# Kernel start-up: schedule of the first transposes, conversions and statistics, and finer-grained load, split and hand-off of the first weight strip

A Trainium2 kernel in raw Bass, reviewed for correctness before it was run.

## The reference

~~~python
import jax
import jax.numpy as jnp
from jax import lax
import numpy as np
D_MODEL = 1024
BATCH = 1
SEQ = 512
DEPTH = 2
PLE_DIM = 256
HEAD_DIM = 64
CHUNK = 128
A_HEADS = 4
A_WIDTH = A_HEADS * HEAD_DIM
B_HEADS = 6
B_WIDTH = B_HEADS * HEAD_DIM
RET_THETA = 10000.0
C_HEADS = 6
C_KV_HEADS = 2
C_GROUP = C_HEADS // C_KV_HEADS
C_WIDTH = C_HEADS * HEAD_DIM
C_KV_WIDTH = C_KV_HEADS * HEAD_DIM
WINDOW = 128
ROPE_THETA = 500000.0
ROPE_DIM = HEAD_DIM // 4
MIX_WIDTH = A_WIDTH + B_WIDTH + C_WIDTH
IN_SIZES = (A_WIDTH, A_WIDTH, B_WIDTH, B_WIDTH, B_WIDTH, B_WIDTH, C_WIDTH, C_KV_WIDTH, C_KV_WIDTH)
IN_WIDTH = 2 * A_WIDTH + 4 * B_WIDTH + C_WIDTH + 2 * C_KV_WIDTH
D_FF = ((8 * D_MODEL + 3 * 256 - 1) // (3 * 256)) * 256
EPS = 1e-6
NEG_INF = -1e30
kernel_name = 'hymba_style_gmlp_retention_swa_hybrid'
def rms_norm(x, w):
    xf = x.astype(jnp.float32)
    y = xf * lax.rsqrt(jnp.mean(xf * xf, axis=-1, keepdims=True) + EPS)
    return (y * w.astype(jnp.float32)).astype(x.dtype)
def head_norm(x):
    xf = x.astype(jnp.float32)
    mu = jnp.mean(xf, axis=-1, keepdims=True)
    var = jnp.mean(jnp.square(xf - mu), axis=-1, keepdims=True)
    return (xf - mu) * lax.rsqrt(var + EPS)
def rope(x, rot_dim, theta):
    s = x.shape[1]
    half = rot_dim // 2
    inv = 1.0 / (theta ** (jnp.arange(half, dtype=jnp.float32) / half))
    ang = jnp.arange(s, dtype=jnp.float32)[:, None] * inv[None, :]
    cos = jnp.cos(ang)[None, :, None, :]
    sin = jnp.sin(ang)[None, :, None, :]
    xr = x[..., :rot_dim].astype(jnp.float32)
    x1, x2 = xr[..., :half], xr[..., half:]
    rot = jnp.concatenate([x1 * cos - x2 * sin, x2 * cos + x1 * sin], axis=-1).astype(x.dtype)
    return jnp.concatenate([rot, x[..., rot_dim:]], axis=-1)
def split_cols(t, sizes):
    out, start = [], 0
    for s in sizes:
        out.append(t[..., start:start + s])
        start += s
    return out
def gmlp_mixer(u, v, ln_w, ln_b, w_s, b_s):
    b, s, _ = u.shape
    nc = s // CHUNK
    u = jax.nn.gelu(u)
    v = jax.nn.gelu(v)
    vn = head_norm(v.reshape(b, s, A_HEADS, HEAD_DIM)).reshape(b, s, A_WIDTH)
    vn = (vn * ln_w.astype(jnp.float32) + ln_b.astype(jnp.float32)).astype(v.dtype)
    vc = vn.reshape(b, nc, CHUNK, A_HEADS, HEAD_DIM)
    causal = jnp.tril(jnp.ones((CHUNK, CHUNK), dtype=bool))
    ws = jnp.where(causal[None], w_s, 0.0)
    mixed = jnp.einsum('hts,bcshd->bcthd', ws, vc) + b_s.T[None, None, :, :, None]
    return u * mixed.reshape(b, s, A_WIDTH)
def retention_mixer(q, k, v, g, gn_w):
    b, s, _ = q.shape
    nc = s // CHUNK
    f32 = jnp.float32
    q = rope(q.reshape(b, s, B_HEADS, HEAD_DIM), HEAD_DIM, RET_THETA).astype(f32)
    k = rope(k.reshape(b, s, B_HEADS, HEAD_DIM), HEAD_DIM, RET_THETA).astype(f32) * (HEAD_DIM ** -0.5)
    v = v.reshape(b, s, B_HEADS, HEAD_DIM).astype(f32)
    gamma = 1.0 - 2.0 ** (-5.0 - jnp.arange(B_HEADS, dtype=f32))
    log_g = jnp.log(gamma)
    idx = jnp.arange(CHUNK, dtype=f32)
    diff = idx[:, None] - idx[None, :]
    d_intra = jnp.where(diff[None] >= 0,
                        jnp.exp(jnp.maximum(diff, 0.0)[None] * log_g[:, None, None]), 0.0)
    d_to_end = jnp.exp((CHUNK - 1 - idx)[:, None] * log_g[None, :])
    d_from_start = jnp.exp((idx + 1.0)[:, None] * log_g[None, :])
    d_chunk = jnp.exp(CHUNK * log_g)
    qc = q.reshape(b, nc, CHUNK, B_HEADS, HEAD_DIM)
    kc = k.reshape(b, nc, CHUNK, B_HEADS, HEAD_DIM)
    vc = v.reshape(b, nc, CHUNK, B_HEADS, HEAD_DIM)
    sc = jnp.einsum('bcthd,bcshd->bchts', qc, kc) * d_intra[None, None]
    o_intra = jnp.einsum('bchts,bcshe->bcthe', sc, vc)
    kv = jnp.einsum('bcshd,sh,bcshe->bchde', kc, d_to_end, vc)
    def step(state, kv_c):
        return state * d_chunk[None, :, None, None] + kv_c, state
    init = jnp.zeros((b, B_HEADS, HEAD_DIM, HEAD_DIM), f32)
    _, prev = lax.scan(step, init, jnp.moveaxis(kv, 1, 0))
    prev = jnp.moveaxis(prev, 0, 1)
    o_cross = jnp.einsum('bcthd,bchde->bcthe', qc, prev) * d_from_start[None, None, :, :, None]
    o = (o_intra + o_cross).reshape(b, s, B_HEADS, HEAD_DIM)
    o = head_norm(o).reshape(b, s, B_WIDTH) * gn_w.astype(f32)
    return (jax.nn.silu(g.astype(f32)) * o).astype(g.dtype)
def swa_sink_mixer(q, k, v, sinks):
    b, s, _ = q.shape
    nc = s // CHUNK
    q = rope(q.reshape(b, s, C_HEADS, HEAD_DIM), ROPE_DIM, ROPE_THETA)
    k = rope(k.reshape(b, s, C_KV_HEADS, HEAD_DIM), ROPE_DIM, ROPE_THETA)
    v = v.reshape(b, s, C_KV_HEADS, HEAD_DIM)
    qb = q.reshape(b, nc, CHUNK, C_KV_HEADS, C_GROUP, HEAD_DIM)
    def banded(t):
        tb = t.reshape(b, nc, CHUNK, C_KV_HEADS, HEAD_DIM)
        prev = jnp.pad(tb[:, :-1], ((0, 0), (1, 0), (0, 0), (0, 0), (0, 0)))
        return jnp.concatenate([prev, tb], axis=2)
    kb, vb = banded(k), banded(v)
    sc = jnp.einsum('bcqhgd,bckhd->bchgqk', qb, kb).astype(jnp.float32) * (HEAD_DIM ** -0.5)
    qpos = jnp.arange(CHUNK)[:, None] + CHUNK
    kpos = jnp.arange(2 * CHUNK)[None, :]
    rel = qpos - kpos
    in_window = (rel >= 0) & (rel < WINDOW)
    first_pad = (jnp.arange(nc)[:, None, None] == 0) & (kpos < CHUNK)[None]
    mask = in_window[None] & ~first_pad
    sc = jnp.where(mask[None, :, None, None], sc, NEG_INF)
    sink = jnp.broadcast_to(sinks.astype(jnp.float32).reshape(1, 1, C_KV_HEADS, C_GROUP, 1, 1),
                            sc.shape[:-1] + (1,))
    probs = jax.nn.softmax(jnp.concatenate([sc, sink], axis=-1), axis=-1)[..., :-1]
    o = jnp.einsum('bchgqk,bckhd->bcqhgd', probs.astype(vb.dtype), vb)
    return o.reshape(b, s, C_WIDTH)
def setup_inputs(seed: int = 0) -> dict:
    key = jax.random.key(seed)
    ks = jax.random.split(key, 19)
    f32 = jnp.float32
    def nrm(k, shape, scale):
        return jax.random.normal(k, shape, f32) * scale
    def gain(k, shape):
        return 1.0 + 0.1 * jax.random.normal(k, shape, f32)
    return {
        'x': nrm(ks[0], (BATCH, SEQ, D_MODEL), 1.0),
        'p': nrm(ks[1], (DEPTH, BATCH, SEQ, PLE_DIM), 1.0),
        'norm_mix_pre': gain(ks[2], (DEPTH, D_MODEL)),
        'w_in': nrm(ks[3], (DEPTH, D_MODEL, IN_WIDTH), D_MODEL ** -0.5),
        'gmlp_ln_w': gain(ks[4], (DEPTH, A_WIDTH)),
        'gmlp_ln_b': nrm(ks[5], (DEPTH, A_WIDTH), 0.02),
        'gmlp_ws': nrm(ks[6], (DEPTH, A_HEADS, CHUNK, CHUNK), CHUNK ** -0.5),
        'gmlp_bs': 1.0 + nrm(ks[7], (DEPTH, A_HEADS, CHUNK), 0.1),
        'ret_gn_w': gain(ks[8], (DEPTH, B_WIDTH)),
        'attn_sinks': nrm(ks[9], (DEPTH, C_HEADS), 0.5),
        'w_out': nrm(ks[10], (DEPTH, MIX_WIDTH, D_MODEL), MIX_WIDTH ** -0.5),
        'norm_mix_post': gain(ks[11], (DEPTH, D_MODEL)),
        'norm_ffn_pre': gain(ks[12], (DEPTH, D_MODEL)),
        'w_ffn_in': nrm(ks[13], (DEPTH, D_MODEL, 2 * D_FF), D_MODEL ** -0.5),
        'w_ffn_out': nrm(ks[14], (DEPTH, D_FF, D_MODEL), D_FF ** -0.5),
        'norm_ffn_post': gain(ks[15], (DEPTH, D_MODEL)),
        'w_ple_gate': nrm(ks[16], (DEPTH, D_MODEL, D_MODEL), D_MODEL ** -0.5),
        'w_ple_proj': nrm(ks[17], (DEPTH, PLE_DIM, D_MODEL), PLE_DIM ** -0.5),
        'ple_norm': gain(ks[18], (DEPTH, D_MODEL)),
    }
def reference(x, p, norm_mix_pre, w_in, gmlp_ln_w, gmlp_ln_b, gmlp_ws, gmlp_bs, ret_gn_w,
              attn_sinks, w_out, norm_mix_post, norm_ffn_pre, w_ffn_in, w_ffn_out,
              norm_ffn_post, w_ple_gate, w_ple_proj, ple_norm):
    for i in range(DEPTH):
        h = rms_norm(x, norm_mix_pre[i])
        proj = h @ w_in[i]
        a_u, a_v, b_q, b_k, b_v, b_g, c_q, c_k, c_v = split_cols(proj, IN_SIZES)
        y_a = gmlp_mixer(a_u, a_v, gmlp_ln_w[i], gmlp_ln_b[i], gmlp_ws[i], gmlp_bs[i])
        y_b = retention_mixer(b_q, b_k, b_v, b_g, ret_gn_w[i])
        y_c = swa_sink_mixer(c_q, c_k, c_v, attn_sinks[i])
        mix = jnp.concatenate([y_a, y_b, y_c], axis=-1) @ w_out[i]
        x = x + rms_norm(mix, norm_mix_post[i])
        h = rms_norm(x, norm_ffn_pre[i])
        gate, up = split_cols(h @ w_ffn_in[i], (D_FF, D_FF))
        f = (jax.nn.silu(gate) * up) @ w_ffn_out[i]
        x = x + rms_norm(f, norm_ffn_post[i])
        ple = rms_norm(p[i] @ w_ple_proj[i], ple_norm[i])
        x = x + jax.nn.sigmoid(x @ w_ple_gate[i]) * ple
    return x
_drawn_inputs = setup_inputs
def setup_inputs(seed=0):
    import zlib
    import numpy as np
    out = dict(_drawn_inputs(seed))
    spreads = {}
    factors = {'gmlp_ln_b': 6.022, 'attn_sinks': 3.251}
    for name, (base, spread) in spreads.items():
        noise = np.random.default_rng([zlib.crc32(name.encode()), seed]).standard_normal(out[name].shape)
        drawn = base * np.exp(spread * noise) if base else spread * noise
        out[name] = jnp.asarray(drawn.astype(out[name].dtype))
    for name, factor in factors.items():
        out[name] = (out[name] * factor).astype(out[name].dtype)
    return out
~~~

## The kernel before

This version passed the check below.

Parts that the change does not touch are left out, as marked.

~~~python
import numpy as np
import concourse.bass as bass
from concourse import mybir
F32 = mybir.dt.float32
F32R = mybir.dt.float32r
BF16 = mybir.dt.bfloat16
I32 = mybir.dt.int32
ALU = mybir.AluOpType
ACT = mybir.ActivationFunctionType
AX = mybir.AxisListType
P = 128
D = 1024
S = 512
TILES = S // P
KD = D // P
HD = 64
A_HEADS = 4
B_HEADS = 6
C_HEADS = 6
BW = B_HEADS * HD
AW = A_HEADS * HD
FF = 2816
FCH = FF // P
PLE = 256
EPS = 1e-6
NEG = -1e30
SLOTS = 3
RAWS = 3
PIECE = 1024
GROUPS = {
# ... lines 31 to 38 left out
GNAMES = list(GROUPS)
# ... lines 40 to 50 left out
STRIPS = plan_strips()
NS = len(STRIPS)
SIDX = {s: i for i, s in enumerate(STRIPS)}
# ... lines 54 to 71 left out
def plan_schedule(depth):
# ... lines 73 to 76 left out
    layer = 0
    def add(*e, lay=None):
        ev.append((layer if lay is None else lay, e))
    def mm(strip, m, lay=None):
        add("mm", strip, m, lay=lay)
    def close(strip):
        add("conv", SIDX[strip] + SLOTS)
    def tail(pair, renew, after):
        lay = layer + (after == "mix")
        for m in range(TILES):
            mm(pair[0], m)
            if m >= 1:
                add(*renew, m - 1)
            if m >= 2 and after != "mix":
                add("T", after, m - 2, lay=lay)
            if m >= 1 and after == "ffn":
                add("pre", after, m - 1, lay=lay)
            if m == TILES - 1:
                close(pair[0])
            mm(pair[1], m)
            if m >= 1 and after == "mix" and lay < depth:
                add("T", after, m - 1, lay=lay)
                if m < TILES - 1:
                    add("pre", after, m - 1, lay=lay)
    for m, stage in ((0, "T"), (0, "conv"), (1, "T"), (0, "pre")):
        add("conv", 0) if stage == "conv" else add(stage, "mix", m)
    for layer in range(depth):
        if layer == 0:
            mm(ins[0], 0)
            add("T", "mix", 2)
            add("conv", 1)
            add("pre", "mix", 1)
            mm(ins[0], 1)
            add("T", "mix", 3)
            add("conv", 2)
            add("pre", "mix", 2)
            mm(ins[0], 2)
            add("pre", "mix", 3)
            mm(ins[1], 0)
            mm(ins[1], 1)
            mm(ins[0], 3)
            close(ins[0])
        at = plan_mixers()
        u = 4
        for s in ins[1:]:
            for m in range(TILES):
                if u >= 6:
                    mm(s, m)
                for e in at.pop(u, ()):
                    add(*e)
                u += 1
            close(s)
        mm(o[0], 0)
        for e in at.pop(52):
            add(*e)
        mm(o[1], 0)
        for e in at.pop(53):
            add(*e)
# ... lines 135 to 144 left out
        close(o[1])
        tail(o[2:], ("post", "mix"), "ffn")
        add("post", "mix", 3)
        close(o[3])
        mm(f[0], 0)
        add("T", "ffn", 2)
        add("pre", "ffn", 3)
        mm(f[1], 0)
        add("T", "ffn", 3)
# ... lines 154 to 180 left out
        for s in g[:2]:
            for m in range(TILES):
                mm(s, m)
            close(s)
        tail(g[2:], ("gated",), "mix")
        nxt = layer + 1
        if nxt < depth:
# ... lines 188 to 190 left out
            mm(ins[0], 1, nxt)
            add("T", "mix", 3, lay=nxt)
            add("pre", "mix", 2, lay=nxt)
            add("pre", "mix", 3, lay=nxt)
            mm(ins[0], 2, nxt)
            mm(ins[1], 0, nxt)
            mm(ins[1], 1, nxt)
            mm(ins[0], 3, nxt)
            add("conv", SIDX[ins[0]] + SLOTS, lay=nxt)
        else:
            add("gated", 3)
    return ev
ACT_EVAC = ["ckv", "cq", "bv", "a", "bg"]
DVE_EVAC = ["bk", "bq"]
POSTS = ["mix", "ffn", "ple"]
TSTAGES = ["mix", "ffn", "gate"]
# ... lines 207 to 224 left out
TABLE_COLS = {}
# ... lines 226 to 230 left out
TABLE_W = _at
def build_trunk(nc, depth, x_in, p_t, pre_mix, w_in, ln_w, ln_b, ws_t, bs_t, gn_w, sinks, w_out,
                post_mix, pre_ffn, w_ffn_in, w_ffn_out, post_ffn, w_gate, w_ple, ple_norm,
                table, later, out):
    KB = 1024
    BASE = (nc.sbuf_base + 31) // 32 * 32
# ... lines 237 to 242 left out
    mid_lo = place("mid_lo", [P, FCH, S], F32R, 92)
    raw = [place(f"raw{i}", [P, PIECE], F32, 136 + 4 * i) for i in range(RAWS)]
    w_hi = [place(f"w_hi{i}", [P, 2 * PIECE], F32R, 148 + 8 * i) for i in range(SLOTS)]
    w_lo = [place(f"w_lo{i}", [P, 2 * PIECE], F32R, 172 + 8 * i) for i in range(SLOTS)]
# ... lines 247 to 321 left out
    rvt = small(6)
    s_v, s_o, v_shift, v_sum = ([decay[:, m, i, :] for m in range(TILES)] for i in range(4))
    gmu = small(4)
    gvar = small(4)
    gvt = small(4)
    gr = [small(4) for _ in range(2)]
    banks = [nc.alloc_psum_tensor(f"bank{i}", [P, 512], F32) for i in range(8)]
    sems = {}
    def sem(name):
        sems[name] = nc.alloc_semaphore(name)
        return sems[name]
    x_loaded = [sem(f"x_loaded{m}") for m in range(TILES)]
    raw_loaded = [sem(f"raw_loaded{i}") for i in range(RAWS)]
    table_loaded = sem("table_loaded")
    ident_loaded = sem("ident_loaded")
    consts_loaded = sem("consts_loaded")
    params_loaded = sem("params_loaded")
    ws_loaded = sem("ws_loaded")
    post_w_loaded = sem("post_w_loaded")
    pre_w_loaded = sem("pre_w_loaded")
    mix_col_loaded = sem("mix_col_loaded")
    ple_w_loaded = sem("ple_w_loaded")
    p_loaded = sem("p_loaded")
    stored = sem("stored")
    hi_ready = sem("hi_ready")
    lo_ready = sem("lo_ready")
    mm_done = sem("mm_done")
    x_T = sem("x_T")
    h_hi_ready = sem("h_hi_ready")
    h_lo_ready = sem("h_lo_ready")
    post_sq = sem("post_sq")
    post_r = sem("post_r")
    x_new = sem("x_new")
    ple_ready = sem("ple_ready")
    pre_sq = sem("pre_sq")
    pre_r = sem("pre_r")
    xn_ready = sem("xn_ready")
    evac_act = sem("evac_act")
    evac_dve = sem("evac_dve")
    ck_roped = sem("ck_roped")
    cq_roped = sem("cq_roped")
    b_roped = sem("b_roped")
    v_summed = sem("v_summed")
    v_ready = sem("v_ready")
    state_zero = sem("state_zero")
    swa_T = sem("swa_T")
    swa_cT = sem("swa_cT")
    swa_cur = sem("swa_cur")
    swa_S = sem("swa_S")
# ... lines 371 to 414 left out
    schedule = plan_schedule(depth)
    order_mm = {(layer, *e[1:]): i for i, (layer, e) in enumerate(
        [entry for entry in schedule if entry[1][0] == "mm"])}
    last_use = {layer * NS + SIDX[strip]: i for (layer, strip, _), i in order_mm.items()}
# ... lines 419 to 452 left out
    def pieces(g):
        layer, (kind, name, i) = g // NS, STRIPS[g % NS]
        def view(w, k0, kn, c0, cn):
            return w[layer, k0 * P:(k0 + kn) * P, c0:c0 + cn].rearrange("(k p) c -> p k c", p=P)
        if kind == "in":
            c0, width = GROUPS[name]
            kn = KD // (1 if width == 256 else 2)
            return [view(w_in, i * kn + j * kn // 2, kn // 2, c0, width) for j in range(2)]
        if kind == "ffn":
            return [view(w_ffn_in, 0, KD, j * FF + i * P, P) for j in range(2)]
        w = {"out": w_out, "fo": w_ffn_out, "gate": w_gate, "ple": w_ple}[kind]
        return [view(w, 2 * i + j, 1, 0, D) for j in range(2)]
    def piece_size(g):
        kind, name, _ = STRIPS[g % NS]
        return GROUPS[name][1] * (4 if GROUPS[name][1] == 256 else 2) if kind == "in" else PIECE
    QUARTERS = [slice(q * D // 4, (q + 1) * D // 4) for q in range(4)]
    def ends(layer, m):
        return layer == depth - 1 and m == TILES - 1
    def in_parts(g, j):
        kind, name, i = STRIPS[g % NS]
        n = piece_size(g)
        if kind == "out" and 2 <= 2 * i + j < 5:
            return [(slice(0, n), gn_col[:, 2 * i + j - 2:2 * i + j - 1])]
        if kind != "in":
            return [(slice(0, n), None)]
        width = GROUPS[name][1]
        kn = n // width
        k0 = (i * 2 + j) * kn
        return [(slice(k * width, (k + 1) * width), mix_col[:, k0 + k:k0 + k + 1]) for k in range(kn)]
    def swa_bank(c, g):
        return banks[4 + 2 * (c % 2) + g]
    def ret_y_bank(c):
        return banks[7] if c < TILES - 1 else banks[5]
    with nc.Block() as block:
        @block.sync
        def _(sp):
            def load_x(m):
                sp.dma_start(x[:, m, :], x_in[m * P:(m + 1) * P, :]).then_inc(x_loaded[m], 16)
            sp.dma_start(tab[:, 0:P], table[:, 0:P]).then_inc(ident_loaded, 16)
            load_x(0)
            sp.dma_start(mix_col[:], pre_mix[0]).then_inc(mix_col_loaded, 16)
            for g in range(depth * NS):
                layer, s = divmod(g, NS)
                if s == 3:
                    if layer:
                        sp.wait_ge(mm_done, used_count((layer - 1) * NS + SIDX[("gate", None, 0)]))
                        sp.wait_ge(x_new, x_count(layer - 1, "ffn", 3))
                    sp.dma_start(wsT[:], ws_t[layer]).then_inc(ws_loaded, 16)
                    sp.dma_start(bs, bs_t[layer]).then_inc(params_loaded, 16)
                    sp.dma_start(snk, sinks[layer:layer + 1, :].partition_broadcast(P)).then_inc(params_loaded, 16)
                    sp.dma_start(gn_col[:], gn_w[layer]).then_inc(params_loaded, 16)
                    sp.dma_start(lnw[:], ln_w[layer:layer + 1, :].partition_broadcast(P)).then_inc(params_loaded, 16)
                    sp.dma_start(lnb[:], ln_b[layer:layer + 1, :].partition_broadcast(P)).then_inc(params_loaded, 16)
                if s == SIDX[("ffn", None, 0)]:
                    sp.wait_ge(ret_o, (layer + 1) * TILES)
                    sp.dma_start(post_w[:], post_mix[layer:layer + 1, :].partition_broadcast(P)).then_inc(post_w_loaded, 16)
                    sp.dma_start(pre_w[:], pre_ffn[layer:layer + 1, :].partition_broadcast(P)).then_inc(pre_w_loaded, 16)
                if s == SIDX[("ffn", None, 6)]:
                    sp.wait_ge(x_new, x_count(layer, "mix", 3))
                    sp.dma_start(post_w[:], post_ffn[layer:layer + 1, :].partition_broadcast(P)).then_inc(post_w_loaded, 16)
                if s == SIDX[("ple", None, 0)]:
                    sp.wait_ge(mm_done, used_count(layer * NS + SIDX[("fo", None, 5)]))
                    sp.dma_start(ple_w[:], ple_norm[layer:layer + 1, :].partition_broadcast(P)).then_inc(ple_w_loaded, 16)
                    if layer + 1 < depth:
                        sp.dma_start(mix_col[:], pre_mix[layer + 1]).then_inc(mix_col_loaded, 16)
                    sp.dma_start(p_raw[:], p_t[layer].rearrange("(k p) t -> p k t", p=P)).then_inc(p_loaded, 16)
                n = piece_size(g)
                for j, view in enumerate(pieces(g)):
                    q = 2 * g + j
                    if q >= RAWS:
                        sp.wait_ge(lo_ready, q - RAWS + 1)
                    dst = raw[q % RAWS][:, 0:n].rearrange("p (k c) -> p k c", k=view.shape[1])
                    sp.dma_start(dst, view).then_inc(raw_loaded[q % RAWS], 16)
                    if q == 1:
                        load_x(1)
                    if q == 2:
                        load_x(2)
                        sp.dma_start(tab[:, P:TABLE_W], table[:, P:TABLE_W]).then_inc(table_loaded, 16)
                        load_x(3)
                        sp.dma_start(later_m[:], later).then_inc(consts_loaded, 16)
            for m in range(TILES - 1):
                sp.wait_ge(x_new, x_count(depth - 1, "gate", m))
                sp.dma_start(out[m * P:(m + 1) * P, :], x[:, m, :]).then_inc(stored, 16)
            for q, cols in enumerate(QUARTERS):
                sp.wait_ge(last_x, q + 1)
                sp.dma_start(out[S - P:S, cols], x[:, TILES - 1, cols]).then_inc(stored, 16)
            sp.wait_ge(stored, 16 * (TILES - 1 + len(QUARTERS)))
        @block.tensor
        def _(pe):
            def mm3(out_ap, a_hi, a_lo, b_hi, b_lo, start, stop):
                pe.matmul(out_ap, a_hi, b_hi, start=start, stop=False, skip_group_check=True)
                pe.matmul(out_ap, a_hi, b_lo, start=False, stop=False, skip_group_check=True)
                return pe.matmul(out_ap, a_lo, b_hi, start=False, stop=stop, skip_group_check=True)
            def ts(m):
                return slice(m * P, (m + 1) * P)
            def mm_in(layer, g, strip, m):
                _, name, i = strip
                width = GROUPS[name][1]
                n = 1 if width == 256 else 2
                kn = KD // n
                if i == 0:
                    gi = GNAMES.index(name)
                    if gi:
                        pe.wait_ge(*evac(layer, GNAMES[gi - 1], m))
                    else:
                        pe.wait_ge(h_lo_ready, t_count(layer, "mix", m))
                hi = w_hi[g % SLOTS][:, 0:kn * width].rearrange("p (k c) -> p k c", k=kn)
                lo = w_lo[g % SLOTS][:, 0:kn * width].rearrange("p (k c) -> p k c", k=kn)
                for k in range(kn):
                    if k % (kn // 2) == 0:
                        pe.wait_ge(lo_ready, 2 * g + 1 + k // (kn // 2))
                    kk = i * kn + k
                    last = mm3(banks[m][:, 0:width], h_hi[:, kk, ts(m)], h_lo[:, kk, ts(m)],
                               hi[:, k, :], lo[:, k, :], kk == 0, kk == KD - 1)
                return last
            def mm_rows(a_hi, a_lo, k0, g, m, first, final):
                for k in range(2):
                    for half in range(2):
                        c = slice(k * D + half * 512, k * D + half * 512 + 512)
                        last = mm3(banks[2 * m + half][:, :], a_hi[:, k0 + k, ts(m)], a_lo[:, k0 + k, ts(m)],
                                   w_hi[g % SLOTS][:, c], w_lo[g % SLOTS][:, c],
                                   first and k == 0, final and k == 1)
                return last
            def mm_end(g):
                for half in range(2):
                    for k in range(2):
                        c = slice(k * D + half * 512, k * D + half * 512 + 512)
                        last = mm3(banks[2 * (TILES - 1) + half][:, :], h_hi[:, KD - 2 + k, ts(TILES - 1)],
                                   h_lo[:, KD - 2 + k, ts(TILES - 1)], w_hi[g % SLOTS][:, c], w_lo[g % SLOTS][:, c],
                                   False, k == 1)
                    if half == 0:
                        last.then_inc(last_half, 1)
                return last
            def mm_ffn(layer, g, strip, m):
                j = strip[2]
                cols = slice(0, S) if m is None else slice(m * S // 2, (m + 1) * S // 2)
                for part in range(2):
                    for k in range(KD):
                        c = slice(part * PIECE + k * P, part * PIECE + (k + 1) * P)
                        last = mm3(banks[2 * (j % 4) + part][:, cols], w_hi[g % SLOTS][:, c],
                                   w_lo[g % SLOTS][:, c], h_hi[:, k, cols], h_lo[:, k, cols],
                                   k == 0, k == KD - 1)
                return last
            def block_of(layer, strip, m):
                g = layer * NS + SIDX[strip]
                kind, _, i = strip
                if kind != "in":
                    pe.wait_ge(lo_ready, 2 * (g + 1))
                if kind == "in":
                    last = mm_in(layer, g, strip, m)
# ... lines 603 to 632 left out
                else:
                    if i == 0:
                        pe.wait_ge(ple_ready, layer * TILES + m + 1)
                    if i == 3 and ends(layer, m):
                        last = mm_end(g)
                    else:
                        last = mm_rows(h_hi, h_lo, 2 * i, g, m, i == 0, i == 3)
                last.then_inc(mm_done, 1)
            def transposes(layer, stage, m):
                src = x[:, m, :]
                if stage == "gate":
                    pe.wait_ge(x_new, x_count(layer, "ffn", m))
                elif stage == "mix" and layer == 0:
                    pe.wait_ge(x_loaded[m], 16)
                elif stage == "mix":
                    pe.wait_ge(x_new, x_count(layer - 1, "gate", m))
                else:
# ... lines 650 to 661 left out
            for layer, e in schedule:
# ... lines 663 to 725 left out
                elif kind == "ret_T":
# ... lines 727 to 731 left out
                    else:
                        pe.wait_ge(y_lo_ready, y_count(layer, ("swa_yT", 2)))
                    for i, src in enumerate((bk, bq)):
                        for j in range(3):
                            last = pe.transpose(banks[4 + i][:, j * P:(j + 1) * P],
# ... lines 737 to 747 left out
                elif kind == "ret_o":
# ... lines 749 to 753 left out
                    for j in range(3):
# ... lines 755 to 757 left out
                        for g in range(2):
                            cols = slice(j * P + g * HD, j * P + (g + 1) * HD)
                            last = pe.matmul(banks[4][:, cols], scm[:, g, j, :], bv[:, c, cols],
                                             start=(c == 0), stop=True, skip_group_check=True)
                    last.then_inc(ret_o, 1)
# ... lines 763 to 779 left out
                elif kind == "gmlp_mix":
# ... lines 781 to 783 left out
                    for hh in range(A_HEADS):
                        col = (hh % 2) * TILES * HD
                        last = pe.matmul(banks[6 + hh // 2][:, col:col + TILES * HD], wsT[:, hh, :],
                                         vn[:, :, hh * HD:(hh + 1) * HD], start=True, stop=True,
                                         skip_group_check=True)
                    last.then_inc(gm_mix, 1)
                elif kind == "gmlp_yT":
                    pe.wait_ge(gm_ya, layer + 1)
                    for k in range(2):
                        for c in range(TILES):
                            last = pe.transpose(banks[6 + k][:, c * P:(c + 1) * P],
                                                uv[:, c, k * P:(k + 1) * P], T_("ident"))
                        last.then_inc(y_T, 1)
        @block.scalar
        def _(act):
            def y_split(layer, e, bank, dst):
                n = y_count(layer, e)
                act.wait_ge(y_T, n)
                act.activation(dst, bank, ACT.Copy).then_inc(y_hi_ready, 1)
            def conv(g):
                if g >= depth * NS:
                    return
                n = piece_size(g)
                if g >= SLOTS:
                    act.wait_ge(mm_done, used_count(g - SLOTS))
                for j in range(2):
                    q = 2 * g + j
                    act.wait_ge(raw_loaded[q % RAWS], 16 * (q // RAWS + 1))
                    if j == 0 and g % NS == 0:
                        act.wait_ge(mix_col_loaded, 16 * (g // NS + 1))
                    if j == 0 and STRIPS[g % NS] == ("out", None, 2):
                        act.wait_ge(params_loaded, 16 * 5 * (g // NS + 1))
                    for cols, col in in_parts(g, j):
                        last = act.activation(w_hi[g % SLOTS][:, j * n + cols.start:j * n + cols.stop],
                                              raw[q % RAWS][:, cols], ACT.Copy,
                                              scale=1.0 if col is None else col)
                    last.then_inc(hi_ready, 1)
            squares = [0, 0]
            def after_squares():
                if squares[0]:
                    act.wait_ge(pre_sq, squares[0])
                if squares[1]:
                    act.wait_ge(post_sq, squares[1])
            def pre(layer, stage, m):
                n = pre_count(layer, stage, m)
                if layer == 0 and stage == "mix":
                    act.wait_ge(x_loaded[m], 16)
                elif stage == "mix":
                    act.wait_ge(x_new, x_count(layer - 1, "gate", m))
                else:
                    act.wait_ge(x_new, x_count(layer, "mix", m))
                if n > 2:
                    act.wait_ge(pre_r, n - 2)
                after_squares()
                squares[0] += 1
                act.activation(junk[:], x[:, m, :], ACT.Square, scale=D ** -0.5,
                               accum_out=ss_pre[n % 2]).then_inc(pre_sq, 1)
            def split_T(layer, stage, m):
                for half in range(2):
                    dst = h_hi[:, 4 * half:4 * half + 4, m * P:(m + 1) * P]
                    act.wait_ge(x_T, t_count(layer, stage, m, half))
                    src = banks[2 * m + half][:, :].rearrange("p (k t) -> p k t", k=4)
                    act.activation(dst, src, ACT.Copy).then_inc(h_hi_ready, 1)
            for layer, e in schedule:
                kind = e[0]
                if kind == "conv":
                    conv(layer * NS + e[1])
                elif kind == "T":
                    split_T(layer, e[1], e[2])
                elif kind == "post":
                    _, stage, m = e
                    n = post_count(layer, stage, m)
                    strip = {"mix": ("out", None, 0), "ffn": ("fo", None, FCH // 2 - 1),
                             "ple": ("ple", None, 0)}[stage]
                    act.wait_ge(mm_done, mm_count(layer, strip, m))
# ... lines 859 to 864 left out
                    act.activation(junk[:, 512:D], banks[2 * m + 1][:, :], ACT.Square, scale=D ** -0.5,
                                   accum_out=ss_post[n % 2][:, 1:2]).then_inc(post_sq, 1)
                    if stage == "ffn" and m == 0:
                        act.wait_ge(p_loaded, 16 * (layer + 1))
                        act.activation(p_hi[:], p_raw[:], ACT.Copy).then_inc(p_hi_ready, 1)
                elif kind == "pre":
                    pre(layer, e[1], e[2])
                elif kind == "gated":
                    m = e[1]
# ... lines 874 to 877 left out
                    if ends(layer, m):
                        for q, cols in enumerate(QUARTERS):
                            if q == 0:
                                act.wait_ge(last_half, 1)
                            if q == 2:
                                act.wait_ge(mm_done, mm_count(layer, ("gate", None, 3), m))
                            act.activation(sig[:, cols], banks[2 * m + q // 2][:, (q % 2) * 256:(q % 2 + 1) * 256],
                                           ACT.Sigmoid).then_inc(last_sig, 1)
                        continue
# ... lines 887 to 958 left out
                elif kind == "mm" and e[1][0] == "in":
# ... lines 960 to 964 left out
                    if name == "ckv":
                        act.wait_ge(pre_r, pre_count(layer, "mix", m))
                        act.activation(ck[:, m, :], banks[m][:, 0:P], ACT.Copy, scale=r_mix[m])
                        act.activation(cv[:, m, :, 0:HD], banks[m][:, P:2 * P].rearrange("p (g d) -> p g d", g=2),
# ... lines 969 to 985 left out
        def _(pool):
# ... lines 987 to 994 left out
            pool.wait_ge(pool_init, 3)
            def pre(layer, stage, m):
                n = pre_count(layer, stage, m)
                pool.wait_ge(pre_sq, n)
# ... lines 999 to 1002 left out
                step(pool.tensor_scalar(t_pre, ss_pre[n % 2], EPS, None, ALU.add))
                last = pool.tensor_tensor(r_mix[m] if stage == "mix" else r_pre[n % 2], t_pre, half_neg[:, 0:1],
                                          ALU.pow)
                last.then_inc(pre_r, 1)
                if stage == "mix":
                    h = slice(m * B_HEADS, (m + 1) * B_HEADS)
                    pool.wait_ge(pre_r, n)
# ... lines 1010 to 1013 left out
            for layer, e in schedule:
                kind = e[0]
                if kind == "post":
# ... lines 1017 to 1024 left out
                    pool.tensor_tensor(r_post[n % 2], t_post, half_neg[:, 0:1], ALU.pow).then_inc(post_r, 1)
                elif kind == "pre":
                    pre(layer, e[1], e[2])
                elif kind == "swa_cur" and e[1] == 0:
                    if layer:
                        pool.wait_ge(x_new, x_count(layer - 1, "ffn", 3))
                    pool.memset(state[:], 0.0).then_inc(state_zero, 1)
                    pool.wait_ge(ws_loaded, 16 * (layer + 1))
                    pool.affine_select(out=wsT[:], in_=wsT[:], compare_op=ALU.is_ge, fill=0.0, base=0,
                                       pattern=[[0, A_HEADS], [1, P]],
                                       channel_multiplier=-1).then_inc(ws_ready, 1)
                elif kind == "mm" and e[1] == group_final("bv"):
                    m = e[2]
                    pool.wait_ge(v_summed, layer * TILES + m + 1)
# ... lines 1039 to 1078 left out
                    vch = vn[:, m, :].rearrange("p (h d) -> p h d", h=A_HEADS)
                    step(pool.tensor_tensor(vch, vch, gr[m % 2][:, :, None].to_broadcast([P, A_HEADS, HD]), ALU.mult))
                    step(pool.tensor_tensor(vn[:, m, :], vn[:, m, :], lnw[:], ALU.mult))
                    pool.tensor_tensor(vn[:, m, :], vn[:, m, :], lnb[:], ALU.add).then_inc(gm_vn, 1)
        @block.vector
        def _(dve):
            counts = {}
            def done(ins, signal):
                counts[signal.name] = counts.get(signal.name, 0) + 1
                ins.then_inc(signal, 1)
                return signal, counts[signal.name]
            def landed(token):
                if token:
                    dve.wait_ge(*token)
            def step(ins):
                landed(done(ins, dve_step))
            def heads(ap, n):
                return ap.rearrange("p (h d) -> p h d", h=n)
            def conv(g):
                if g >= depth * NS:
                    return
                n = piece_size(g)
                for j in range(2):
                    q = 2 * g + j
                    dve.wait_ge(hi_ready, q + 1)
                    lo = w_lo[g % SLOTS][:, j * n:(j + 1) * n]
                    hi = w_hi[g % SLOTS][:, j * n:(j + 1) * n].bitcast(F32)
                    for cols, col in in_parts(g, j):
                        if col is None:
                            last = dve.tensor_tensor(lo, raw[q % RAWS][:, cols], hi, ALU.subtract)
                        else:
                            last = dve.scalar_tensor_tensor(out=lo[:, cols], in0=raw[q % RAWS][:, cols],
                                                            scalar=col, in1=hi[:, cols],
                                                            op0=ALU.mult, op1=ALU.subtract)
                    done(last, lo_ready)
            def pre(layer, m):
                n = pre_count(layer, "ffn", m)
                dve.wait_ge(pre_r, n)
                if xn_count(layer, m) > 2:
                    lay, r = divmod(xn_count(layer, m) - 3, TILES)
                    dve.wait_ge(x_T, t_count(lay, "ffn", r))
                dve.wait_ge(pre_w_loaded, 16 * (layer + 1))
                done(dve.scalar_tensor_tensor(out=xn[(xn_count(layer, m) - 1) % 2][:], in0=x[:, m, :],
                                              scalar=r_pre[n % 2], in1=pre_w[:], op0=ALU.mult, op1=ALU.mult), xn_ready)
            def rope_full(layer, which, m):
                dst = (bk, bq)[which]
                xr = banks[m][:, 0:BW].rearrange("p (h s d) -> p h s d", h=6, s=2)
                ar = rope_a[:].rearrange("p (h s d) -> p h s d", h=6, s=2)
                br = rope_b[:].rearrange("p (h s d) -> p h s d", h=6, s=2)
                cos = T_("rcos")[:, m * 32:(m + 1) * 32][:, None, None, :].to_broadcast([P, 6, 2, 32])
                sin = T_("rsin")[:, m * 32:(m + 1) * 32][:, None, None, :].to_broadcast([P, 6, 2, 32])
                landed(spent.get("rope"))
                dve.tensor_tensor(ar, xr, cos, ALU.mult)
                landed(done(dve.tensor_tensor(br, xr, sin, ALU.mult), evac_dve))
                o = dst[:, m, :].rearrange("p (h s d) -> p h s d", h=6, s=2)
                dve.tensor_tensor(o[:, :, 0, :], ar[:, :, 0, :], br[:, :, 1, :], ALU.subtract)
                spent["rope"] = done(dve.tensor_tensor(o[:, :, 1, :], ar[:, :, 1, :], br[:, :, 0, :], ALU.add), b_roped)
            def rope_part(buf, n, m, signal):
                xr = heads(buf, n)[:, :, 0:16].rearrange("p h (s d) -> p h s d", s=2)
# ... lines 1138 to 1144 left out
                dve.tensor_tensor(xr[:, :, 0, :], ar[:, :, 0, :], br[:, :, 1, :], ALU.subtract)
                spent["rope"] = done(dve.tensor_tensor(xr[:, :, 1, :], ar[:, :, 1, :], br[:, :, 0, :], ALU.add), signal)
            def y_split(layer, e, bank, hi, lo):
                dve.wait_ge(y_hi_ready, y_count(layer, e))
                done(dve.tensor_tensor(lo, bank, hi.bitcast(F32), ALU.subtract), y_lo_ready)
            def mask3(ap):
                return ap[:, None, :].to_broadcast([P, 3, P])
            dve.wait_ge(pool_init, 3)
            spent = {}
            def split_T(layer, stage, m):
                for half in range(2):
# ... lines 1156 to 1158 left out
                    dve.wait_ge(h_hi_ready, t_count(layer, stage, m, half))
                    done(dve.tensor_tensor(lo, src, hi.bitcast(F32), ALU.subtract), h_lo_ready)
            for layer, e in schedule:
                kind = e[0]
                if kind == "conv":
                    conv(layer * NS + e[1])
                elif kind == "T":
                    split_T(layer, e[1], e[2])
                elif kind == "post":
# ... lines 1168 to 1171 left out
                    else:
                        dve.wait_ge(post_w_loaded, 16 * (2 * layer + (1 if stage == "mix" else 2)))
                    dve.wait_ge(post_r, n)
                    wrow = ple_w if stage == "ple" else post_w
                    if stage != "ple":
                        landed(spent.get("upd"))
                    for half in range(2):
                        c = slice(half * 512, half * 512 + 512)
                        dst = ple_n[:, m, c] if stage == "ple" else upd[:, c]
                        last = dve.scalar_tensor_tensor(out=dst, in0=banks[2 * m + half][:, :],
                                                        scalar=r_post[n % 2], in1=wrow[:, c],
                                                        op0=ALU.mult, op1=ALU.mult)
                    if stage == "ple":
                        done(last, ple_ready)
                    else:
                        step(last)
                        spent["upd"] = done(dve.tensor_tensor(x[:, m, :], x[:, m, :], upd[:], ALU.add), x_new)
                    if stage == "ffn" and m == 0:
                        dve.wait_ge(p_hi_ready, layer + 1)
                        done(dve.tensor_tensor(p_lo[:], p_raw[:], p_hi[:].bitcast(F32),
                                          ALU.subtract), p_lo_ready)
                elif kind == "pre":
                    if e[1] == "ffn":
                        pre(layer, e[2])
                elif kind == "gated":
                    m = e[1]
                    if ends(layer, m):
                        for q, cols in enumerate(QUARTERS):
                            dve.wait_ge(last_sig, q + 1)
                            step(dve.tensor_tensor(sig[:, cols], sig[:, cols], ple_n[:, m, cols], ALU.mult))
                            done(dve.tensor_tensor(x[:, m, cols], x[:, m, cols], sig[:, cols], ALU.add), last_x)
                        continue
                    dve.wait_ge(sig_ready, layer * TILES + m + 1)
                    dve.wait_ge(ple_ready, layer * TILES + m + 1)
                    step(dve.tensor_tensor(sig[:], sig[:], ple_n[:, m, :], ALU.mult))
                    done(dve.tensor_tensor(x[:, m, :], x[:, m, :], sig[:], ALU.add), x_new)
                elif kind == "mid":
                    j = e[1]
# ... lines 1210 to 1335 left out
_ORDER = ["x_in", "p_t", "pre_mix", "w_in", "ln_w", "ln_b", "ws_t", "bs_t", "gn_w", "sinks", "w_out",
          "post_mix", "pre_ffn", "w_ffn_in", "w_ffn_out", "post_ffn", "w_gate", "w_ple", "ple_norm",
          "table", "later"]
def kernel(x, p, norm_mix_pre, w_in, gmlp_ln_w, gmlp_ln_b, gmlp_ws, gmlp_bs, ret_gn_w, attn_sinks,
# ... lines 1340 to 1359 left out
    for name in _ORDER:
        a = np.ascontiguousarray(values[name])
        arrays[f"in_{name}"] = a
        args.append(nc.dram_tensor(f"in_{name}", a.shape, mybir.dt.from_np(a.dtype), kind="ExternalInput").ap())
    out = nc.dram_tensor("out", [S, D], F32, kind="ExternalOutput").ap()
# ... lines 1365 to 1368 left out
~~~

## The change

The change shortens the time before the first projection matmuls of layer 0. The transposes of x tile 1 move behind the first matmul block, so the PE no longer waits for the second x load before it starts. The two pieces of the first weight strip arrive as two half DMAs each. ACT and DVE hand over each 256-column part on its own, parts 0 to 2 of a piece with `first_hi` and `first_lo` and part 3 with `hi_ready` and `lo_ready`, so every k step of the first block can start as soon as its own weights are split.

~~~diff
--- before.py
+++ after.py
@@ -97,17 +97,19 @@
             if m >= 1 and after == "mix" and lay < depth:
                 add("T", after, m - 1, lay=lay)
                 if m < TILES - 1:
                     add("pre", after, m - 1, lay=lay)
-    for m, stage in ((0, "T"), (0, "conv"), (1, "T"), (0, "pre")):
-        add("conv", 0) if stage == "conv" else add(stage, "mix", m)
+    add("T", "mix", 0)
+    add("conv", 0)
+    add("pre", "mix", 0)
     for layer in range(depth):
         if layer == 0:
             mm(ins[0], 0)
-            add("T", "mix", 2)
+            add("T", "mix", 1)
             add("conv", 1)
             add("pre", "mix", 1)
             mm(ins[0], 1)
+            add("T", "mix", 2)
             add("T", "mix", 3)
             add("conv", 2)
             add("pre", "mix", 2)
             mm(ins[0], 2)
@@ -342,8 +344,11 @@
     mix_col_loaded = sem("mix_col_loaded")
     ple_w_loaded = sem("ple_w_loaded")
     p_loaded = sem("p_loaded")
     stored = sem("stored")
+    first_raw = [sem(f"first_raw{i}") for i in range(2)]
+    first_hi = sem("first_hi")
+    first_lo = sem("first_lo")
     hi_ready = sem("hi_ready")
     lo_ready = sem("lo_ready")
     mm_done = sem("mm_done")
     x_T = sem("x_T")
@@ -521,9 +526,13 @@
                     q = 2 * g + j
                     if q >= RAWS:
                         sp.wait_ge(lo_ready, q - RAWS + 1)
                     dst = raw[q % RAWS][:, 0:n].rearrange("p (k c) -> p k c", k=view.shape[1])
-                    sp.dma_start(dst, view).then_inc(raw_loaded[q % RAWS], 16)
+                    if q < 2:
+                        sp.dma_start(dst[:, 0:2, :], view[:, 0:2, :]).then_inc(first_raw[q], 16)
+                        sp.dma_start(dst[:, 2:4, :], view[:, 2:4, :]).then_inc(raw_loaded[q], 16)
+                    else:
+                        sp.dma_start(dst, view).then_inc(raw_loaded[q % RAWS], 16)
                     if q == 1:
                         load_x(1)
                     if q == 2:
                         load_x(2)
@@ -558,9 +567,13 @@
                         pe.wait_ge(h_lo_ready, t_count(layer, "mix", m))
                 hi = w_hi[g % SLOTS][:, 0:kn * width].rearrange("p (k c) -> p k c", k=kn)
                 lo = w_lo[g % SLOTS][:, 0:kn * width].rearrange("p (k c) -> p k c", k=kn)
                 for k in range(kn):
-                    if k % (kn // 2) == 0:
+                    if g == 0 and k % 4 < 3:
+                        pe.wait_ge(first_lo, k - k // 4 + 1)
+                    elif g == 0:
+                        pe.wait_ge(lo_ready, k // 4 + 1)
+                    elif k % (kn // 2) == 0:
                         pe.wait_ge(lo_ready, 2 * g + 1 + k // (kn // 2))
                     kk = i * kn + k
                     last = mm3(banks[m][:, 0:width], h_hi[:, kk, ts(m)], h_lo[:, kk, ts(m)],
                                hi[:, k, :], lo[:, k, :], kk == 0, kk == KD - 1)
@@ -807,14 +820,21 @@
                 if g >= SLOTS:
                     act.wait_ge(mm_done, used_count(g - SLOTS))
                 for j in range(2):
                     q = 2 * g + j
-                    act.wait_ge(raw_loaded[q % RAWS], 16 * (q // RAWS + 1))
+                    if q < 2:
+                        act.wait_ge(first_raw[q], 16)
+                    else:
+                        act.wait_ge(raw_loaded[q % RAWS], 16 * (q // RAWS + 1))
                     if j == 0 and g % NS == 0:
                         act.wait_ge(mix_col_loaded, 16 * (g // NS + 1))
                     if j == 0 and STRIPS[g % NS] == ("out", None, 2):
                         act.wait_ge(params_loaded, 16 * 5 * (g // NS + 1))
-                    for cols, col in in_parts(g, j):
+                    for i, (cols, col) in enumerate(in_parts(g, j)):
+                        if q < 2 and i:
+                            last.then_inc(first_hi, 1)
+                        if q < 2 and i == 2:
+                            act.wait_ge(raw_loaded[q], 16)
                         last = act.activation(w_hi[g % SLOTS][:, j * n + cols.start:j * n + cols.stop],
                                               raw[q % RAWS][:, cols], ACT.Copy,
                                               scale=1.0 if col is None else col)
                     last.then_inc(hi_ready, 1)
@@ -1099,12 +1119,19 @@
                     return
                 n = piece_size(g)
                 for j in range(2):
                     q = 2 * g + j
-                    dve.wait_ge(hi_ready, q + 1)
+                    if q >= 2:
+                        dve.wait_ge(hi_ready, q + 1)
                     lo = w_lo[g % SLOTS][:, j * n:(j + 1) * n]
                     hi = w_hi[g % SLOTS][:, j * n:(j + 1) * n].bitcast(F32)
-                    for cols, col in in_parts(g, j):
+                    for i, (cols, col) in enumerate(in_parts(g, j)):
+                        if q < 2 and i:
+                            done(last, first_lo)
+                        if q < 2 and i < 3:
+                            dve.wait_ge(first_hi, 3 * j + i + 1)
+                        elif q < 2:
+                            dve.wait_ge(hi_ready, q + 1)
                         if col is None:
                             last = dve.tensor_tensor(lo, raw[q % RAWS][:, cols], hi, ALU.subtract)
                         else:
                             last = dve.scalar_tensor_tensor(out=lo[:, cols], in0=raw[q % RAWS][:, cols],
~~~

## The check

The check is the build for the chip, then a run in the instruction-level simulator with its race detector on. The run must end, and the outputs must be finite and agree with the reference within bounds. The ways it can end:

A. it passes
B. a data race: two accesses to the same memory (SBUF, PSUM or DRAM) that nothing orders, a PSUM bank conflict among them
C. a semaphore race: a wait that different increments can meet, or an increment or clear that is not ordered with a wait and can change what the wait sees
D. deadlock or hang: instructions wait on each other for ever, whether the build finds the cycle, the simulator stops, or the run times out
E. NaN or inf turns up in an output or on the way
F. wrong values: finite, but they differ from the reference by more than the check allows
G. a read of memory that was never written or still holds another tile's data, or an access out of bounds
H. the build refuses the kernel: no space, an operand or instruction that the hardware rules do not allow, or a check of the builder such as low-precision accumulation
I. the chip stops the program with an error

## The review, before the run

**Shape of strip 0.** The new code needs four k rows per piece. `plan_mixers` resumes at event 52, which is 13 input strips of 4 blocks. That fits one 256-wide group (`ckv`) and six two-strip groups. `ckv` also heads `ACT_EVAC` and is the branch shown waiting on `pre_r`. With width 256, `kn` is 8, each piece is `view` [128, 4, 256], and `in_parts` gives four parts. So `view[:, 0:2, :]` and `view[:, 2:4, :]` cover the piece exactly and do not overlap. The `GROUPS` order itself is not shown. A 384-wide first group would give only two parts per piece.

**raw buffers.** The first half signals `first_raw[q]` and the second signals `raw_loaded[q]`. ACT waits `first_raw[q]` before parts 0 and 1 (columns 0:512), and `raw_loaded[q]` at `i == 2`, before parts 2 and 3. Each `raw_loaded` semaphore still gains 16 per piece, so the later wait `16 * (q // RAWS + 1)` holds. Piece 3 reuses `raw[0]` after `lo_ready >= 1`. That increment sits on DVE part 3, which waited `hi_ready >= 1`, which follows ACT's waits for both halves. The old readers and both old DMAs are therefore ordered before the refill. The refill's increments also cannot satisfy the first `raw_loaded` wait.

**first_hi.** ACT increments on parts 0, 1 and 2 of each piece, giving 1, 2, 3 and then 4, 5, 6. Part 3 carries `hi_ready`. DVE waits `3 * j + i + 1` for i < 3, which gives the same six values, then `hi_ready >= q + 1`. Each `last.then_inc` is attached before `last` is replaced, so no instruction is signalled twice.

**first_lo.** DVE increments likewise for parts 0 to 2, and part 3 carries `lo_ready`. PE waits `k - k // 4 + 1`: k = 0, 1, 2 gives 1, 2, 3, and k = 4, 5, 6 gives 4, 5, 6. For k = 3 and 7 it waits `lo_ready` 1 and 2. Every wait can be met and each names exactly its own part. Blocks m = 1 to 3 repeat waits already satisfied. Each of these semaphores has one engine producing it in order.

**w_hi and w_lo.** PE reads part k while ACT and DVE write later parts, at disjoint columns. The hi values are ordered through `first_hi` and then `first_lo`. `mix_col_loaded` is still waited before the first activation, so DVE's scalar column is covered. Slot reuse at g = 3 still waits on `mm_done`.

**PSUM.** T m uses banks 2m and 2m+1, and the first group's mm m uses bank m.
- mm 0 writes bank 0 after T 0 is split.
- T 1 then writes banks 2 and 3 while ACT may evacuate bank 0.
- mm 1 writes bank 1 after T 1's `h_lo_ready` count.
- T 2 and T 3 write banks 4 to 7, untouched so far.
- mm 2 and mm 3 enter banks 2 and 3 after T 2 and T 3 are split, hence after T 1 is.

No bank has two engines unordered.

**Deadlock.** PE runs T 0, mm 0, T 1, mm 1, T 2, T 3. ACT runs T 0, conv 0, pre 0, evacuate 0, T 1, conv 1, pre 1. DVE follows the same list. Evacuating block m needs `pre_r` for m, and pre m precedes mm m for all four tiles. SP issues pieces 0 to 2, all x tiles and the table with no wait on compute, and its first wait is met by conv 0. No cycle appears.

**Counts from the schedule.** The relative order of T events, of pre events and of mm events is unchanged, so `t_count`, `pre_count` and `order_mm` are stable. Layer 1 has g = NS, which takes the old path everywhere.

**Numerics and build.** The arithmetic and accumulation order are unchanged. Four semaphores and two DMAs are added. Slicing an AP after `rearrange` is already used elsewhere in the kernel.

The place that deserves the least trust is the `k % 4` and `first_lo` numbering, because it rests on the hidden `GROUPS` order.

Chances: A 93%, B 2%, C 1%, D 2%, E 0.3%, F 0.5%, G 0.4%, H 0.6%, I 0.2%.

Forecast: A

## The result

The version passed the check.

## An earlier try

An earlier version of this change failed with a semaphore race:

~~~text
SemaphoreRace: Activation (I-7857) waits for semaphore $104 raw_loaded0 >= 16, which can be met by SP (I-121) (incremented it to 16) and also by SP (I-122) (incremented it to 32): on hardware the wait may pass after either.
~~~

From that version to this one:

~~~diff
--- before.py
+++ after.py
@@ -339,18 +339,19 @@
     consts_loaded = sem("consts_loaded")
     params_loaded = sem("params_loaded")
     ws_loaded = sem("ws_loaded")
     post_w_loaded = sem("post_w_loaded")
     pre_w_loaded = sem("pre_w_loaded")
     mix_col_loaded = sem("mix_col_loaded")
     ple_w_loaded = sem("ple_w_loaded")
     p_loaded = sem("p_loaded")
     stored = sem("stored")
+    first_raw = [sem(f"first_raw{i}") for i in range(2)]
     first_hi = sem("first_hi")
     first_lo = sem("first_lo")
     hi_ready = sem("hi_ready")
     lo_ready = sem("lo_ready")
     mm_done = sem("mm_done")
     x_T = sem("x_T")
     h_hi_ready = sem("h_hi_ready")
     h_lo_ready = sem("h_lo_ready")
     post_sq = sem("post_sq")
@@ -466,20 +467,18 @@
             return [view(w_ffn_in, 0, KD, j * FF + i * P, P) for j in range(2)]
         w = {"out": w_out, "fo": w_ffn_out, "gate": w_gate, "ple": w_ple}[kind]
         return [view(w, 2 * i + j, 1, 0, D) for j in range(2)]
     def piece_size(g):
         kind, name, _ = STRIPS[g % NS]
         return GROUPS[name][1] * (4 if GROUPS[name][1] == 256 else 2) if kind == "in" else PIECE
     QUARTERS = [slice(q * D // 4, (q + 1) * D // 4) for q in range(4)]
     def ends(layer, m):
         return layer == depth - 1 and m == TILES - 1
-    def raw_count(q):
-        return 16 * (q // RAWS + 1 + (q % RAWS < 2))
     def in_parts(g, j):
         kind, name, i = STRIPS[g % NS]
         n = piece_size(g)
         if kind == "out" and 2 <= 2 * i + j < 5:
             return [(slice(0, n), gn_col[:, 2 * i + j - 2:2 * i + j - 1])]
         if kind != "in":
             return [(slice(0, n), None)]
         width = GROUPS[name][1]
         kn = n // width
@@ -523,19 +522,19 @@
                         sp.dma_start(mix_col[:], pre_mix[layer + 1]).then_inc(mix_col_loaded, 16)
                     sp.dma_start(p_raw[:], p_t[layer].rearrange("(k p) t -> p k t", p=P)).then_inc(p_loaded, 16)
                 n = piece_size(g)
                 for j, view in enumerate(pieces(g)):
                     q = 2 * g + j
                     if q >= RAWS:
                         sp.wait_ge(lo_ready, q - RAWS + 1)
                     dst = raw[q % RAWS][:, 0:n].rearrange("p (k c) -> p k c", k=view.shape[1])
                     if q < 2:
-                        sp.dma_start(dst[:, 0:2, :], view[:, 0:2, :]).then_inc(raw_loaded[q], 16)
+                        sp.dma_start(dst[:, 0:2, :], view[:, 0:2, :]).then_inc(first_raw[q], 16)
                         sp.dma_start(dst[:, 2:4, :], view[:, 2:4, :]).then_inc(raw_loaded[q], 16)
                     else:
                         sp.dma_start(dst, view).then_inc(raw_loaded[q % RAWS], 16)
                     if q == 1:
                         load_x(1)
                     if q == 2:
                         load_x(2)
                         sp.dma_start(tab[:, P:TABLE_W], table[:, P:TABLE_W]).then_inc(table_loaded, 16)
                         load_x(3)
@@ -816,28 +815,31 @@
                 act.activation(dst, bank, ACT.Copy).then_inc(y_hi_ready, 1)
             def conv(g):
                 if g >= depth * NS:
                     return
                 n = piece_size(g)
                 if g >= SLOTS:
                     act.wait_ge(mm_done, used_count(g - SLOTS))
                 for j in range(2):
                     q = 2 * g + j
-                    act.wait_ge(raw_loaded[q % RAWS], raw_count(q) - (16 if q < 2 else 0))
+                    if q < 2:
+                        act.wait_ge(first_raw[q], 16)
+                    else:
+                        act.wait_ge(raw_loaded[q % RAWS], 16 * (q // RAWS + 1))
                     if j == 0 and g % NS == 0:
                         act.wait_ge(mix_col_loaded, 16 * (g // NS + 1))
                     if j == 0 and STRIPS[g % NS] == ("out", None, 2):
                         act.wait_ge(params_loaded, 16 * 5 * (g // NS + 1))
                     for i, (cols, col) in enumerate(in_parts(g, j)):
                         if q < 2 and i:
                             last.then_inc(first_hi, 1)
                         if q < 2 and i == 2:
-                            act.wait_ge(raw_loaded[q], raw_count(q))
+                            act.wait_ge(raw_loaded[q], 16)
                         last = act.activation(w_hi[g % SLOTS][:, j * n + cols.start:j * n + cols.stop],
                                               raw[q % RAWS][:, cols], ACT.Copy,
                                               scale=1.0 if col is None else col)
                     last.then_inc(hi_ready, 1)
             squares = [0, 0]
             def after_squares():
                 if squares[0]:
                     act.wait_ge(pre_sq, squares[0])
                 if squares[1]:
~~~

## Which parts matter

Each of these was run through the same check:

- the change without its part at lines 525 to 562 (from `sp.dma_start(dst, view).then_inc(raw_loaded[q % RAWS], 16)`) of the kernel before: deadlocked ("DeadlockException: Deadlock detected! / simulate(): machine quiescent with 50 timeline(s) still parked — deadlock: /   core 0 I-130: parked on SemWait { wait: SyncWait { sync_type: semaphore, id: 123, ant_name: Some("lo_ready"), wait_mode: sem_ge_imm, wait_value: Some(1), wait_reg: None }, receive_overhead_ns: 0 }")
- the change without its part at lines 816 to 1106 (from `for cols, col in in_parts(g, j):`) of the kernel before: failed with a data race ("RaceCondition: Single-core race (core 0) / READ(raw0_54) without proper synchronization with prior op WRITE(raw0_54) that updates raw_loaded0 to 16, but this READ only waited on raw_loaded0 >= 0. The prior op is SDMA packets on HWDGE queue of SP (qSPDynamicHW) engines 0,1,2,3,4,5,6,7,8,9,10,11,12,13,14,15 (#4 on engine 0). / Prior Instruction I-122 :  SP DMACopy out=[dt.float32@raw0_54_set+512:[[1024, 128], [256, 2], [1, 256]]] in=[dt.float32@in_w_in_set+690560:[[2688, 128], [344064, 2], [1, 256]]] queue=qSPDynamicHW mode=Copy oob_is_err=True cce_op=AluO")

## Why

**Two half loads, two semaphores.** Each of the first two pieces now arrives as two DMAs. The first half signals `first_raw[q]` and the second signals `raw_loaded[q]`. ACT waits `act.wait_ge(first_raw[q], 16)` before parts 0 and 1, and `act.wait_ge(raw_loaded[q], 16)` at `i == 2`, before parts 2 and 3.

The earlier try decides this place. There both halves incremented `raw_loaded[q]`, and ACT waited for 16 and later for 32. The checker refused the first wait because I-121 and I-122 could each meet it. Issue order does not settle which DMA's increments arrive first. In the passing version each wait has one DMA that can meet it.

**The second wait.** The run without the ACT and DVE loop changes kept the split DMAs and the `first_raw` wait but lost the wait at `i == 2`. It failed with a read of `raw0` unordered with I-122's write; the read had waited only on `raw_loaded0 >= 0`. I-122 writes `raw0` from element 512 on. In code order the first reader of those columns is ACT's part 2.

**The half must be signalled.** The run without the DMA split and the PE waits deadlocked. In code order:
- SP issues pieces 0, 1 and 2, then waits `lo_ready` 1 before piece 3.
- ACT splits T 0, then enters `conv(0)` and waits `first_raw[0]`, which nothing increments in that variant.
- DVE enters its own `conv(0)` and waits `first_hi` 1, which ACT would give only after that wait.

So `lo_ready` stays at 0. The parked wait printed is `lo_ready` 1. SP and, in that variant, PE both have it, and the message does not say which was printed.

**The part numbering.** ACT and DVE each signal parts 0 to 2 of a piece on `first_hi` and `first_lo`, and part 3 on `hi_ready` and `lo_ready`. DVE waits `3 * j + i + 1`, so 1 to 3 and then 4 to 6. PE waits `k - k // 4 + 1`, which gives 1, 2, 3 for k = 0 to 2 and 4, 5, 6 for k = 4 to 6. For k = 3 and 7 it waits `lo_ready` 1 and 2.

One too low would let PE read a part of `w_lo` still being written. A seventh `first_lo` would never come (both not run). The scheme needs four parts per piece. The DMA printed for I-122 confirms this: it moves two k rows of 256 columns at raw offset 512, so a piece is four such rows.

**Refilling `raw[0]`.** Piece 3 waits `lo_ready` 1, which DVE gives on part 3 of piece 0. That part waited `hi_ready` 1, which ACT gives after waiting for both halves. Old reads and writes are therefore ordered before the refill. ACT's wait for piece 3 is 32: 16 from the second half and 16 from the refill.

**The schedule.** PE now runs T 0, mm 0, T 1, mm 1, T 2, T 3. Each mm m waits for the split of tile m, and T m still precedes mm m, so that wait does not point forward. Moving T 1 behind mm 1 would hang PE on `h_lo_ready` (not run). The order among T events is unchanged, so the counts stay right. The T m split reads banks 2m and 2m+1, while mm m writes bank m. Blocks 2 and 3 enter banks 2 and 3 only after T 1 is split.

**Not settled.** No run removed the schedule change or the PE numbering alone. How much time the change saves is not shown.

## On a chip

A pass in the simulator does not show how much earlier the first matmuls start on a chip, and nothing shown measures it. By the page "DMA: Bandwidth & Descriptors" of the Trainium skill, up to 16 engines post separate increments for one DMA, so on hardware a semaphore shared by two halves in flight could reach 16 with neither half complete. The separate `first_raw` semaphores in the code avoid that.

## The review in hindsight

The forecast of A was right. The deciding step was the raw-buffer paragraph: "ACT waits `first_raw[q]` before parts 0 and 1 (columns 0:512), and `raw_loaded[q]` at `i == 2`, before parts 2 and 3." The left-out run that raced on `raw0` and the earlier semaphore race both fall on this place. The review also traced the refill by piece 3 and ruled out its increments meeting the first wait.

One flaw is real. The review counted `raw_loaded` correctly but never said why the two halves need different semaphores, which is where the earlier try failed. It gave its least trust to the part numbering instead. That concern was reasonable with `GROUPS` left out, and the printed DMA of I-122, with rows of 256 columns, now closes it.

## What to carry to other kernels

When one load is split so that a consumer can start on the first part, give each part in flight its own semaphore. A wait for 16 on a semaphore that both parts increment can be met by either one. Then check that every reader of the later part is ordered behind a wait for that part, and that each new semaphore waited on has an instruction that increments it. The runs with a part left out failed on exactly those two points, one with a race and one with a deadlock.
